# A change to a kernel

A Trainium2 kernel in Tile. Each change is traced through the code before it is run; then its result is given, and at the end why.

## The inputs

From the reference program:

~~~python
D_MODEL = 1024
BATCH = 1
SEQ = 256
DEPTH = 1
POOL_WIDTH = D_MODEL // 2
POOL_WINDOWS = (2, 4, 8, 16)
POOL_GROUPS = len(POOL_WINDOWS)
POOL_GC = POOL_WIDTH // POOL_GROUPS
HEAD_DIM = 64
ATTN_HEADS = (D_MODEL // 2) // HEAD_DIM
ATTN_WIDTH = ATTN_HEADS * HEAD_DIM
MOBA_BLOCK = 256
MOBA_TOPK = 3
QUERY_CHUNK = 64
ROPE_THETA = 500000.0
ROT_DIM = HEAD_DIM // 4
N_BRANCH = 2
IN_WIDTH = 2 * POOL_WIDTH + 4 * ATTN_WIDTH + N_BRANCH * D_MODEL
EPS = 1e-6
DEPTH_2 = 2
CHUNK = 64
Q_BLOCK = 128
N_HEADS_SB = 8
N_HEADS_DIFF = 4
N_HEADS_CHUNK = D_MODEL // HEAD_DIM
D_SB = N_HEADS_SB * HEAD_DIM
D_DIFF = N_HEADS_DIFF * 2 * HEAD_DIM
D_MIX = D_SB + D_DIFF
D_IN_EVEN = 3 * D_SB + 3 * D_DIFF
ROT_DIM_2 = HEAD_DIM // 4
LEFT_CHUNKS = 8
BAND = (LEFT_CHUNKS + 1) * CHUNK
REL_CLIP = 128
N_REL = 2 * REL_CLIP + 1
D_FF_DENSE = 2816
N_EXPERTS = 8
TOP_K = 2
D_FF_EXPERT = 3584
RMS_EPS = 1e-6
N_EVEN = (DEPTH_2 + 1) // 2
N_ODD = DEPTH_2 // 2
F32 = jnp.float32
DEPTH_3 = 2
def setup_inputs(seed=0):
    out = dict(first_inputs(seed))
    for name, value in second_inputs(seed + 1).items():
        if name != "x":
            out[name + "_2"] = value
    for name, value in third_inputs(seed + 2).items():
        if name != "x":
            out[name + "_3"] = value
    return out
def setup_inputs(seed=0):
    import zlib
    import numpy as np
    out = dict(_drawn_inputs(seed))
    spreads = {}
    factors = {'b_ada': 2.69,
     'ev_q_norm_2': 3.016,
     'od_attn_norm_2': 2.671,
     'od_q_norm_2': 3.609,
     'od_k_norm_2': 3.009,
     'nsa_pe_k_3': 64.0,
     'nsa_pe_v_3': 4.875,
     'norm_g_3': 3.029,
     'nsa_w_ck1_3': 4.294,
     'nsa_w_ck2_3': 4.076}
    for name, (base, spread) in spreads.items():
        noise = np.random.default_rng([zlib.crc32(name.encode()), seed]).standard_normal(out[name].shape)
        drawn = base * np.exp(spread * noise) if base else spread * noise
        out[name] = jnp.asarray(drawn.astype(out[name].dtype))
    for name, factor in factors.items():
        out[name] = (out[name] * factor).astype(out[name].dtype)
    return out
~~~

## The kernel

This version passes the check below. Parts that the changes do not touch are left out, as marked.

~~~python
import math
from collections import deque
from contextlib import ExitStack
import numpy as np
import concourse.bass as bass
import concourse.tile as tile
from concourse import mybir
F32 = mybir.dt.float32
F32R = mybir.dt.float32r
BF16 = mybir.dt.bfloat16
I32 = mybir.dt.int32
AF = mybir.ActivationFunctionType
ALU = mybir.AluOpType
AX = mybir.AxisListType.X
# ... lines 15 to 22 stand in the diff
VECS = ["ev_q_norm_2", "ev_k_norm_2", "ev_lambda_q1_2", "ev_lambda_k1_2", "ev_lambda_q2_2", "ev_lambda_k2_2", "ev_subln_2"]
N_ROWS = sum(n for _, n in ROWS)
def rope_cols(pos):
    inv = np.float32(500000.0) ** (-np.arange(0, 16, 2, dtype=np.float32) / np.float32(16))
    ang = pos.astype(np.float32)[:, None] * inv.astype(np.float32)[None, :]
    c, s = np.cos(ang).astype(np.float32), np.sin(ang).astype(np.float32)
    return np.concatenate([c, c], 1), np.concatenate([-s, s], 1)
def shape_constants():
    i = np.arange(128)
    p, f = i[:, None], i[None, :]
    neg = np.float32(NEG)
    z = np.float32(0)
    cst = [
        (p == f).astype(np.float32),
        np.where(p < f, z, neg),
        np.zeros((128, 128), np.float32),
        np.where(f <= p, z, -neg),
        np.zeros((128, 128), np.float32),
        np.where((p < 64) & (f >= 64), -neg, z),
        (p < f).astype(np.float32),
        -(p >= f).astype(np.float32),
        (p <= f).astype(np.float32),
        np.broadcast_to(f, (128, 128)).astype(np.float32),
    ]
    inv = (np.float32(500000.0) ** (-np.arange(0, 16, 2, dtype=np.float32) / np.float32(16))).astype(np.float32)
    cst.append(np.broadcast_to(np.tile(inv, 2)[None], (128, 16)))
    cst = np.ascontiguousarray(np.concatenate(cst, 1), dtype=np.float32)
    band = np.zeros((4, 256, 256), np.float32)
    t = np.arange(256)
    for g, w in enumerate((2, 4, 8, 16)):
        cnt = np.minimum(t + 1, w).astype(np.float32)
        inside = (t[:, None] <= t[None, :]) & (t[:, None] > t[None, :] - w)
        band[g] = np.where(inside, np.float32(1) / cnt[None, :], z) - np.eye(256, dtype=np.float32)
    b0 = band[:, :128, :].transpose(1, 0, 2).reshape(128, 1024)
    b1 = band[:, 128:, 128:].transpose(1, 0, 2).reshape(128, 512)
    band = np.ascontiguousarray(np.concatenate([b0, b1], 1))
    co, si = rope_cols(t)
    rope = np.stack([co, si], 1).reshape(2, 128, 2, 16).transpose(1, 0, 2, 3)
    cend = (i % 32) * 16 + 31
    cc, cs = rope_cols(cend)
    ropec = np.stack([cc, cs], 1)
    c32 = np.arange(32)
    valid = ((c32[None, :] * 16 + 31 <= t[:, None]) & (c32[None, :] < 15)).reshape(2, 128, 32).transpose(1, 0, 2)
    addm = np.where(valid, z, -neg)
    addm[:, :, 15:] = -2 * neg
    rope = np.concatenate([rope.reshape(128, 64), ropec.reshape(128, 32), valid.astype(np.float32).reshape(128, 64),
                           addm.reshape(128, 64)], 1)
    rope = np.ascontiguousarray(rope, dtype=np.float32)
    sel = np.zeros((128, 4, 128), np.float32)
    for g in range(4):
        for r in range(4):
            for c in range(32):
                sel[32 * g + c, g, 32 * r + c] = 1
    return {"cst": cst, "band": band, "rope": rope, "sel4": sel}
class K:
    def __init__(s, ctx, tc, A):
        s.tc, s.nc, s.A = tc, tc.nc, A
        nc = s.nc
        s.cp = ctx.enter_context(tc.tile_pool(name="consts", bufs=1))
        s.ring = ctx.enter_context(tc.tile_pool(name="ring", bufs=1))
        s.st = ctx.enter_context(tc.tile_pool(name="state", bufs=1))
        s.psp = ctx.enter_context(tc.tile_pool(name="psum", bufs=1, space=bass.MemoryType.PSUM))
        nc.scalar.preload_act_table_set("exp_and_others")
        s.nx = 0
        s.ahead = {}
# ... lines 88 to 93 stand in the diff
        v = lambda i: cst[:, i * 128:(i + 1) * 128]
        s.ident, s.strict, s.negtri, s.utri, s.iota = v(0), v(6), v(7), v(8), v(9)
        s.m_causal, s.m_chunk = cst[:, 256:512], cst[:, 512:768]
        rows = s.st.tile([128, 256], F32, tag="sq", name="rows", bufs=2)[:, 0:128]
        nc.sync.dma_start(out=rows[0:N_ROWS, :], in_=A["rows"])
        nc.scalar.dma_start(out=s.ident, in_=A["cst"][:, 0:128])
        s.ones = s.cp.tile([128, 128], F32, name="ones")
        nc.vector.memset(s.ones, 1.0)
        s.negones = s.cp.tile([128, 128], F32, name="negones")
        nc.vector.memset(s.negones, -1.0)
        p = s.ps("tp")
        nc.tensor.transpose(p[:, :N_ROWS], rows[:N_ROWS, :], s.ident[:N_ROWS, :N_ROWS])
        s.cs = s.cp.tile([128, 8, 2], F32R, name="cs")
        nc.vector.tensor_copy(s.cs[:, :, 0], p[:, :8])
        nc.vector.tensor_tensor(out=s.cs[:, :, 1], in0=p[:, :8], in1=s.cs[:, :, 0].bitcast(F32), op=ALU.subtract)
        cols = s.cp.tile([128, N_ROWS], F32, name="cols")
        nc.vector.tensor_copy(cols, p[:, :N_ROWS])
        s.col = {}
        r = 0
        for n, k in ROWS:
            s.col[n] = cols[:, r:r + k]
            r += k
        s.cst = cst
    def more_constants(s):
        nc = s.nc
        nc.sync.dma_start(out=s.cst[:, 128:], in_=s.A["cst"][:, 128:])
        cb = s.cp.tile([128, 4, 128], BF16, name="cb")
        nc.vector.tensor_copy(cb[:, 0:2], s.cst[:, :256].rearrange("p (a b) -> p a b", b=128))
        nc.vector.tensor_copy(cb[:, 2], s.strict)
        nc.vector.tensor_copy(cb[:, 3], s.ones)
        s.idb, s.m_strict, s.before, s.onesb = (cb[:, i] for i in range(4))
    def load_x(s):
        s.x0 = s.newx()
        x0 = s.A["x"].rearrange("a (t p) d -> p (a t) d", p=128)
        for t in range(2):
            s.nc.sync.dma_start(out=s.x0[:, t], in_=x0[:, t])
        return s.x0
    def ps(s, tag):
        return s.psp.tile([128, 512], F32, tag=tag, name="ps_" + tag, bufs={"mm": 4, "dn": 2, "tp": 2}[tag])
    def mm(s, out, lhsT, rhs, start=True, stop=True):
        s.nc.tensor.matmul(out, lhsT, rhs, start=start, stop=stop, skip_group_check=True)
    def newx(s):
        return s.st.tile([128, 2, D], F32, tag="x", name="x", bufs=2)
    def row(s, pool, ap, n, tag, bufs=1):
        t = pool.tile([128, n], F32, tag=tag, name=tag, bufs=bufs)
        s.nc.gpsimd.dma_start(out=t, in_=ap.partition_broadcast(128))
        return t
    def rsqrt(s, pool, a, n, scale, tag, pool_engine=False):
        v = s.nc.vector
        w = pool.tile([128, 4, n], F32, tag=tag, name=tag, bufs=2)
        b, y, q, h = (w[:, i] for i in range(4))
        v.tensor_scalar(b, a, scale, EPS, op0=ALU.mult, op1=ALU.add)
        v.tensor_scalar(y.bitcast(I32), b.bitcast(I32), 1, None, op0=ALU.arith_shift_right)
        v.tensor_scalar(y.bitcast(I32), y.bitcast(I32), -1, 0x5f3759df, op0=ALU.mult, op1=ALU.add)
        if pool_engine:
            v = s.nc.gpsimd
        v.tensor_scalar(h, b, -0.5, None, op0=ALU.mult)
        for _ in range(3):
            v.tensor_tensor(out=q, in0=y, in1=y, op=ALU.mult)
            v.tensor_tensor(out=q, in0=q, in1=h, op=ALU.mult)
            if pool_engine:
                v.tensor_scalar(q, q, 1.5, None, op0=ALU.add)
                v.tensor_tensor(out=y, in0=q, in1=y, op=ALU.mult)
# ... lines 157 to 173 stand in the diff
        out = []
# ... lines 175 to 188 stand in the diff
    def tok_src(s, W, kc, ch, c, w):
        return W[kc * 128:(kc + ch) * 128, c:c + w].rearrange("(k p) n -> p k n", p=128)
    def proj_tok(s, *a, **k):
        for _ in s.proj_tok_g(*a, **k):
            pass
    def proj_feat(s, *a, **k):
        for _ in s.proj_feat_g(*a, **k):
            pass
    def behind(s, *gens):
        s.bg.extend(gens)
    def fill(s, n):
        s.due += n
        while s.due >= 1 and s.bg:
            s.due -= 1
            if next(s.bg[0], s) is s:
                s.bg.popleft()
        if not s.bg:
            s.due = 0
    def flush(s):
        while s.bg:
            s.fill(1)
    def proj_tok_g(s, a, W, c0, n, evac, nt=2, after=None, tail=False):
        ah, al = a
        KC = W.shape[0] // 128
        for c in range(0, n, 512):
            w = min(512, n - c)
            ps = [s.ps("mm") for _ in range(nt)]
            last = tail and c + 512 >= n and KC <= 4
            got, n_ = [], 0
            for kc in range(0, KC, 4):
                ch = min(4, KC - kc)
                got += [(kc + k0, hi, lo) for k0, hi, lo in s.wload(s.tok_src(W, kc, ch, c0 + c, w), ch, w)]
                if last and kc + ch < KC:
                    continue
                for ts in ([(t,) for t in range(nt)] if last else [range(nt)]):
                    for k0, hi, lo in got:
                        ks = range(hi.shape[1])
                        for i, (x, y) in enumerate(((ah, hi), (al, hi), (ah, lo))):
                            for k in ks:
                                for t in ts:
                                    s.mm(ps[t][:, :w], x[:, k0 + k, t * 128:(t + 1) * 128], y[:, k],
                                         start=(k0 == 0 and i == 0 and k == 0),
                                         stop=(k0 + k == KC - 1 and i == 2))
                            n_ += len(ks)
                            if n_ % 4 == 0 and (k0 + k < KC - 1 or i < 2):
                                yield
                    if last:
                        evac(c, w, ts[0], ps[ts[0]][:, :w])
                        yield
                got = []
            if not last:
                for t in range(nt):
                    evac(c, w, t, ps[t][:, :w])
            if after is not None:
                after(c // 128, (c + w) // 128)
            yield
    def proj_feat_g(s, a, W, c0, n, evac):
        ah, al = a
        KC = W.shape[0] // 128
        w = 2048 // KC // 256 * 256
        f = 0
        for c in range(0, n, w):
            for b, hi, lo in s.wload(W[:, c0 + c:c0 + c + w].rearrange("(k p) n -> p k n", p=128), KC, w, by_col=True):
                for o in range(0, hi.shape[2], 128):
                    if f == 0:
                        ps = s.ps("mm").rearrange("p (f t) -> p f t", f=2)
                    for i, (x, y) in enumerate(((ah, hi), (al, hi), (ah, lo))):
# ... lines 256 to 262 left out
    def split(s, hi, lo, src):
        s.nc.scalar.activation(hi, src, AF.Copy)
        s.nc.vector.tensor_tensor(out=lo, in0=src, in1=hi.bitcast(F32), op=ALU.subtract)
    def hl(s, pool, shape, tag, bufs=1):
        tags = tag if isinstance(tag, list) else [tag + "h", tag + "l"]
        return [pool.tile(shape, F32R, tag=e, name=e, bufs=bufs) for e in tags]
    def to_T(s, pool, src, KC, tag, cols=None, shift=None, bufs=1):
        nc = s.nc
        h, l = s.hl(pool, [128, KC, 256], tag, bufs)
        for k in range(0, KC, 2):
            p = s.ps("tp").rearrange("p (f t) -> p f t", f=2)
            for f in range(2):
                for t in range(2):
                    nc.tensor.transpose(p[:, f, t * 128:(t + 1) * 128], src[:, t, (k + f) * 128:(k + f + 1) * 128],
                                        s.ident)
            if cols is None:
                s.split(h[:, k:k + 2], l[:, k:k + 2], p)
                continue
            for f in range(2):
                g = cols[:, k + f:k + f + 1]
                o = h[:, k + f]
                if shift is None:
# ... lines 285 to 293 left out
    def squares(s, x, ss, cols):
        for t in range(2):
            for i, (a, b) in enumerate(cols):
                q = s.st.tile([128, 512], BF16, tag="sq", name="sq", bufs=2)
                s.nc.scalar.activation(q[:, :b - a], x[:, t, a:b], AF.Square, accum_out=ss[:, t, a // 512:a // 512 + 1])
    def rstd(s, ss, pool_engine=False):
        t = s.st.tile([128, 2], F32, tag="ssum", name="ssum", bufs=2)
        s.nc.vector.tensor_tensor(out=t, in0=ss[:, :, 0], in1=ss[:, :, 1], op=ALU.add)
        return s.rsqrt(s.st, t, 2, 1.0 / D, "rs2", pool_engine)
# ... lines 303 to 310 left out
    def fill_T(s, h, x, k0, k1, cols=None, at=0):
        nc = s.nc
        for k in range(k0, k1, 2):
# ... lines 314 to 318 left out
            if cols is None:
# ... lines 320 to 347 left out
    def pairs_T(s, pool, src, n, tag, scale=None):
        o = pool.tile([128, n, 256], F32, tag=tag, name=tag)
        for k in range(0, n, 2):
            p = s.ps("tp").rearrange("p (f t) -> p f t", f=2)
            for f in range(2):
                for t in range(2):
                    s.nc.tensor.transpose(p[:, f, t * 128:(t + 1) * 128], src[:, t, (k + f) * 128:(k + f + 1) * 128],
                                          s.ident)
            if scale is not None:
# ... lines 357 to 360 left out
    def softmax(s, pool, q, k, sums, bias, negated=True, extra=()):
# ... lines 362 to 371 left out
        for t, (a, b) in enumerate(cut):
# ... lines 373 to 377 left out
        for t, (a, b) in enumerate(cut):
# ... lines 379 to 396 left out
    def qk_softmax_pv(s, pl, q, k, v, sums, bias, O, cc, negated=True, extra=()):
# ... lines 398 to 400 left out
    def scaled(s, out, O, ri):
        n = ri.shape[-1]
        s.nc.vector.tensor_tensor(out=out.rearrange("p (h d) -> p h d", h=n), in0=O.rearrange("p (h d) -> p h d", h=n),
                                  in1=ri[:, :, None].to_broadcast([128, n, O.shape[-1] // n]), op=ALU.mult)
    def causal(s):
        return s.m_causal[:, 128:256], s.m_causal
    def block1(s, x, _h, _close):
        nc, A = s.nc, s.A
        with s.tc.tile_pool(name="b1", bufs=1) as pl:
            Wada = A["w_ada"].rearrange("a k n -> (a k) n")
            def mod_rows(c):
                p = s.ps("mm")
                for i in range(2):
                    for k0, hi, lo in s.wload(s.tok_src(Wada, 4 * i, 4, c, 512), 4, 512):
                        for j, y in enumerate((hi, lo)):
                            for k in range(hi.shape[1]):
# ... lines 417 to 426 left out
            for half in range(2):
# ... lines 428 to 433 left out
                if half == 0:
# ... lines 435 to 438 left out
                    xn = pl.tile([128, 2, D], F32, tag="sq", name="xn")
                    nc.vector.tensor_scalar(xn[:, 0], x[:, 0], r[:, 0:1], None, op0=ALU.mult)
                    nc.scalar.activation(xn[:, 1], x[:, 1], AF.Copy, scale=r[:, 1:2])
            for half in range(2):
                with s.tc.high_priority():
                    pc = pcs[half]
                    hs = slice(half * 4, half * 4 + 4)
                    for j in range(2):
                        o = slice(j * 8 + half * 4, j * 8 + half * 4 + 4)
                        nc.vector.tensor_tensor(out=mod[:, o], in0=pc[:, 4 * j:4 * j + 4], in1=s.col["b_ada"][:, o], op=ALU.add)
                    nc.vector.scalar_tensor_tensor(out=G[:, hs], in0=mod[:, 8 + half * 4:12 + half * 4], scalar=1.0,
                                                   in1=s.col["g_norm"][:, hs], op0=ALU.add, op1=ALU.mult)
# ... lines 451 to 481 left out
            O = [s.ps("mm") for _ in range(2)]
# ... lines 483 to 509 left out
            nc.vector.tensor_scalar(psc, s.col["pool_scale"], 0.5, None, op0=ALU.mult)
# ... lines 511 to 528 left out
            gate = s.row(pl, A["b_ada"][0, 2048:3072], D, "v")
# ... lines 530 to 549 left out
            s.proj_feat(yp, A["w_pool_up"].rearrange("a k n -> (a k) n"), 0, D, ev_up(0))
            s.proj_feat(ya, A["w_attn_up"].rearrange("a k n -> (a k) n"), 0, D, ev_up2)
            gf = pl.tile([128, 8], F32, name="gf")
            nc.vector.tensor_tensor(out=gf, in0=s.col["g_final"], in1=s.col["ev_attn_norm_2"], op=ALU.mult)
            gr = s.row(pl, A["g_final"], D, "mb")
            xo = s.newx()
# ... lines 556 to 560 left out
            s.proj_tok(mg, A["w_out"].rearrange("a k n -> (a k) n"), 0, D, ev_out, after=blk, tail=True)
            r0 = cl()
            x1 = s.newx()
            ss1 = s.st.tile([128, 2, 2], F32, tag="ss", name="ss", bufs=2)
            for t in range(2):
                nc.vector.scalar_tensor_tensor(out=x1[:, t], in0=xo[:, t], scalar=r0[:, t:t + 1], in1=gr, op0=ALU.mult,
                                               op1=ALU.mult)
            s.squares(x1, ss1, [(0, 512), (512, 1024)])
            def close():
                r1 = s.rstd(ss1)
                r = s.st.tile([128, 2], F32, name="r01")
                nc.vector.tensor_tensor(out=r, in0=r0, in1=r1, op=ALU.mult)
# ... lines 573 to 577 left out
    def final_norm(s, pl, x, ss, g, tag="grow", bufs=1):
        gr = s.row(pl, g, D, tag, bufs)
        r = s.rstd(ss)
        xo = s.newx()
# ... lines 582 to 597 left out
    def sincos(s):
        nc, A = s.nc, s.A
        with s.tc.tile_pool(name="trig", bufs=1) as pl:
# ... lines 601 to 616 left out
            for bits in (8, 8, 8, 24):
                if bits < 24:
                    e = 2.0 ** (bits - 1 - math.floor(math.log2(rest)))
                    part = math.floor(rest * e) / e
                else:
                    part = float(np.float32(rest))
                rest -= part
                nc.vector.scalar_tensor_tensor(out=a, in0=k, scalar=-part, in1=a, op0=ALU.mult, op1=ALU.add)
# ... lines 625 to 633 left out
    def even_mixer(s, x, h, close):
        nc, A = s.nc, s.A
        s.nP = 4
        with s.tc.tile_pool(name="ev", bufs=1) as pl:
# ... lines 638 to 641 left out
            W = A["ev_w_in_2"].rearrange("a k n -> (a k) n")
# ... lines 643 to 647 left out
            s.proj_tok(h, W, 1536, 1536, ev_qkv)
# ... lines 649 to 673 left out
            def stick_qk(b):
                return s.proj_feat_g(h, W, b * 128, 256, lambda i, p: ev_qk(b + i, p))
            s.behind(s.proj_tok_g(h, W, 1024, 512, lambda c, w, t, p: nc.scalar.activation(
# ... lines 677 to 685 left out
            O = [s.ps("mm") for _ in range(2)]
            def stick(pi):
                po = s.ps("mm")
                for o in (0, 64):
# ... lines 690 to 706 left out
                    w = pl.tile([128, 512], F32, tag="th", name="W", bufs=2)[:, :384]
# ... lines 708 to 712 left out
            def diff(n):
# ... lines 714 to 722 left out
                for t, (a, b) in enumerate(((0, 128), (128, 384))):
# ... lines 724 to 748 left out
            xo = s.newx()
# ... lines 750 to 752 left out
            s.behind(s.proj_tok_g(odf, Wo[512:1024], 0, D, s.residual(x, xo)))
# ... lines 754 to 757 left out
            nh, blk, cl = s.open_norm(s.col["ev_ffn_norm_2"], xo)
            s.proj_tok(osb, Wo[0:512], 0, D, s.residual(xo, xo), after=blk, tail=True)
            return xo, nh, cl
    def dense_ffn(s, x, h, close):
        nc, A = s.nc, s.A
        with s.tc.tile_pool(name="ffn", bufs=1) as pl:
            R = s.row_of(pl, close(), "R")
            Rb = R[:, None, :].to_broadcast([128, 2, 256])
            Wg, Wu, Wd = (A[n].rearrange("a k n -> (a k) n") for n in ("ev_w_gate_2", "ev_w_up_2", "ev_w_down_2"))
            act = s.hl(pl, [128, 22, 256], "act")
            for c in range(0, 22, 2):
# ... lines 769 to 772 left out
                s.proj_feat(h, Wg, c * 128, 256, ev_gate)
# ... lines 774 to 777 left out
                s.proj_feat(h, Wu, c * 128, 256, ev_up)
            xo = s.newx()
            nh, blk, cl = s.open_norm(s.col["od_attn_norm_2"], xo)
            s.proj_tok(act, Wd, 0, D, s.residual(x, xo), after=blk)
            return xo, nh, cl
    def odd_mixer(s, x, h, close):
        nc, A = s.nc, s.A
        with s.tc.tile_pool(name="od", bufs=1) as pl:
            r = close()
            W = A["od_w_qkv_2"].rearrange("a k n -> (a k) n")
# ... lines 788 to 790 left out
            nc.vector.scalar_tensor_tensor(out=gk, in0=s.col["od_q"], scalar=0.125, in1=s.col["od_k"], op0=ALU.mult,
                                           op1=ALU.mult)
            on = pl.tile([128, 2, D], F32, name="on")
            sums = pl.tile([128, 2, 16], F32, name="sums")
            ri = pl.tile([128, 2, 16], F32, name="ri")
            def qk_g(qk, half):
                ev = lambda i: lambda c, w, t, p: nc.scalar.activation(qk[:, t, i], p, AF.Copy, scale=r[:, t:t + 1])
                return [s.proj_tok_g(h, W, i * D + half * 512, 512, ev(i)) for i in range(2)]
            def v_of(half):
                v = pl.tile([128, 2, 512], F32, tag="v", name="v", bufs=2)
                s.proj_tok(h, W, 2 * D + half * 512, 512,
                           lambda c, w, t, p: nc.scalar.activation(v[:, t], p, AF.Copy, scale=r[:, t:t + 1]))
                return v
            def biases(half):
                bias = pl.tile([128, 8, 256], F32, tag="bias", name="bias")
                nc.gpsimd.dma_start(out=bias, in_=bass.AP(tensor=F.tensor, offset=F.offset + half * 8 * 383,
# ... lines 807 to 810 left out
                O = [s.ps("mm") for _ in range(2)]
# ... lines 812 to 824 left out
            xo = s.newx()
# ... lines 826 to 848 left out
            T, after, cl = s.open_moe(pl, xo)
            s.proj_tok(oT, Wo[512:1024], 0, D, s.residual(xo, xo), after=after, tail=True)
            return xo, T, cl
    def open_moe(s, pl, xo):
        nc, A = s.nc, s.A
        gr = s.row(pl, A["od_ffn_norm_2"][0], D, "grow")
        rt = pl.tile([128, 8, 8], F32, name="rt")
        nc.gpsimd.dma_start(out=rt, in_=A["od_router_2"][0].rearrange("(k p) n -> p k n", p=128))
        T = s.hl(s.st, [128, 2, D], "h")
        ss = s.st.tile([128, 2, 2], F32, tag="ss", name="ss", bufs=2)
        pr = s.ps("dn")
        def after(k0, k1):
            cs = slice(k0 * 128, k1 * 128)
            xn = pl.tile([128, 2, 512], F32, tag="v", name="xn", bufs=2)
            for t in range(2):
                nc.vector.tensor_tensor(out=xn[:, t], in0=xo[:, t, cs], in1=gr[:, cs], op=ALU.mult)
                s.split(T[0][:, t, cs], T[1][:, t, cs], xn[:, t])
# ... lines 866 to 879 left out
        return T, after, lambda: (s.rstd(ss), pr)
    def fox(s, x, h, close):
        nc, A = s.nc, s.A
        with s.tc.tile_pool(name="fx", bufs=1) as pl:
# ... lines 884 to 888 left out
            W = A["fox_w_in_3"].rearrange("a k n -> (a k) n")
# ... lines 890 to 894 left out
            def gates():
                p = s.few(pl, h, W[:, 3072:3088], 16)
# ... lines 897 to 912 left out
                for i in range(3):
                    nc.vector.tensor_copy(oh[32 * i:32 * i + 16, :], s.ident[0:16, 0:16])
                    part = pl.tile([16, 256], BF16, tag="part", name="part", bufs=2)
                    nc.vector.tensor_copy(part, nct)
                    nc.vector.tensor_copy(c3[32 * i:32 * i + 16, :], part)
                    if i < 2:
                        nc.vector.tensor_tensor(out=nct, in0=nct, in1=part, op=ALU.subtract)
            qT = pl.tile([128, 8, 256], F32, name="qT")
            kT = pl.tile([128, 8, 256], F32, name="kT")
            v = pl.tile([128, 2, D], F32, name="v")
            y = pl.tile([128, 2, D], F32, name="y")
            zs = pl.tile([128, 2, D], F32, name="zs")
            sums = pl.tile([128, 2, 16], F32, name="sums")
            ri = pl.tile([128, 2, 16], F32, name="ri")
            def project(half):
# ... lines 928 to 932 left out
                return [s.proj_tok_g(h, W, 2 * D + half * 512, 512, lambda c, w, t, p: nc.scalar.activation(
                            v[:, t, hc], p, AF.Copy, scale=r[:, t:t + 1])),
                        s.proj_feat_g(h, W, half * 512, 512, to(qT, Rq)),
                        s.proj_feat_g(h, W, D + half * 512, 512, to(kT, R))]
# ... lines 937 to 942 left out
            for half in range(2):
                hc = slice(half * 512, half * 512 + 512)
                s.behind(*(project(1) if half == 0 else [s.gate_g(pl, h, W, 3088, zs, r)]))
                O = [s.ps("mm") for _ in range(2)]
# ... lines 947 to 961 left out
            return s.gated_out(pl, x, Wo, y, zs, s.col["norm_g_3"][:, 8:16], ("oa", "ob"))
    def few(s, pl, h, W, n):
        (_, hi, lo), = s.wload(W.rearrange("(k p) n -> p k n", p=128), 8, n)
        p = s.ps("tp")
        for i, (a, b) in enumerate(((h[0], hi), (h[1], hi), (h[0], lo))):
# ... lines 967 to 974 left out
    def gate_g(s, pl, h, W, c0, zs, r):
# ... lines 976 to 983 left out
        return s.proj_tok_g(h, W, c0, D, ev)
    def gated_out(s, pl, x, Wo, y, zs, cols, tags):
        nc = s.nc
        xo = s.newx()
        for half in range(2):
# ... lines 989 to 994 left out
            if half == 0:
                s.proj_tok(yT, Wo[0:512], 0, D, s.residual(x, xo))
        if cols is None:
# ... lines 998 to 1003 left out
        s.proj_tok(yT, Wo[512:1024], 0, D, s.residual(xo, xo), after=blk, tail=True)
        return xo, nh, cl
    def compress_g(s, pl, X, pe, w1, w2, out):
# ... lines 1007 to 1013 left out
        Lf = pl.tile([128, 2, D], F32, tag="zs", name="Lf").rearrange("p t d -> p (t d)")[:, 0:960].rearrange(
# ... lines 1015 to 1025 left out
        ph = s.ps("mm")
        for c in range(0, 16, 8):
            for k0, hi, lo in s.wload(w1[c * 128:(c + 8) * 128, :].rearrange("(k p) n -> p k n", p=128), 8, 256):
                for i, (a, b) in enumerate(((L[0], hi), (L[1], hi), (L[0], lo))):
# ... lines 1030 to 1046 left out
    def nsa(s, x, h, close):
        nc, A = s.nc, s.A
        with s.tc.tile_pool(name="ns", bufs=1) as pl:
# ... lines 1050 to 1052 left out
            W = A["nsa_w_in_3"].rearrange("a k n -> (a k) n")
# ... lines 1054 to 1061 left out
            def ev_kv(c, w, t, p):
                for i in range(2):
                    src = p[:, i * 256:(i + 1) * 256].rearrange("p (g d) -> p g d", d=64)[:, :, None, :]
                    o, src = dup[:, t, i], src.to_broadcast([128, 4, 2, 64])
                    if i:
                        nc.vector.tensor_scalar(o, src, r[:, t:t + 1], None, op0=ALU.mult)
                    else:
                        nc.scalar.activation(o, src, AF.Copy, scale=r[:, t:t + 1])
            s.proj_tok(h, W, D, 512, ev_kv)
# ... lines 1071 to 1082 left out
            kc, vc = (pl.tile([128, 2, 64], F32, name="c" + n) for n in "kv")
            q = pl.tile([128, 2, D], F32, name="q")
            kv = pl.tile([128, 2, 2, 512], F32, name="kv")
            s.behind(s.proj_tok_g(h, W, 0, D, lambda c, w, t, p: nc.scalar.activation(
                         q[:, t, c:c + w], p, AF.Copy, scale=rq[:, t:t + 1])),
                     s.proj_tok_g(h, W, 1536, 1024, lambda c, w, t, p: nc.scalar.activation(
                         kv[:, t, c // 512], p, AF.Copy, scale=r[:, t:t + 1])))
            s.fill(6)
            for n, X, o in zip("kv", Xs, (kc, vc)):
# ... lines 1092 to 1097 left out
            nc.vector.tensor_tensor(out=rt[:, 0], in0=kc[:, 0, 0:16], in1=tabc[:, 0], op=ALU.mult)
            nc.vector.tensor_tensor(out=rt[:, 1, 0:8], in0=kc[:, 0, 8:16], in1=tabc[:, 1, 0:8], op=ALU.mult)
            nc.vector.tensor_tensor(out=rt[:, 1, 8:16], in0=kc[:, 0, 0:8], in1=tabc[:, 1, 8:16], op=ALU.mult)
            nc.vector.tensor_tensor(out=kc[:, 0, 0:16], in0=rt[:, 0], in1=rt[:, 1], op=ALU.add)
            nc.vector.tensor_copy(kc[:, 1], kc[:, 0])
            p = s.ps("tp")
            nc.tensor.transpose(p[:, 0:128], kc.rearrange("p a d -> p (a d)"), s.ident)
# ... lines 1105 to 1109 left out
            zs = pl.tile([128, 2, D], F32, name="zs")
            gate = s.gate_g(pl, h, W, 2608, zs, r)
# ... lines 1112 to 1125 left out
            p = s.few(pl, h, W[:, 2560:2608], 48)
# ... lines 1127 to 1140 left out
            y = pl.tile([128, 2, D], F32, name="y")
            def compressed_g():
                for t in range(2):
                    ps = s.ps("mm")
# ... lines 1145 to 1157 left out
                    nc.gpsimd.tensor_tensor(out=Pc, in0=Pc, in1=valid[:, t, None, :].to_broadcast([128, 16, 32]),
                                            op=ALU.mult)
                    yield
                    pt = s.ps("tp")
                    for g in range(4):
                        nc.tensor.transpose(pt[:, g * 128:(g + 1) * 128],
                                            Pc[:, 4 * g:4 * g + 4].rearrange("p h c -> p (h c)"), s.ident)
                    PcT = pl.tile([128, 4, 128], F32, tag="th", name="PcT", bufs=2)
                    nc.scalar.activation(PcT, pt.rearrange("p (g q) -> p g q", g=4), AF.Copy)
                    nc.vector.reciprocal(m[:, 2], m[:, 1])
                    nc.vector.tensor_tensor(out=m[:, 2], in0=m[:, 2], in1=g4[:, t, :, 0], op=ALU.mult)
                    yield
                    for half in range(2):
                        O = s.ps("mm")
                        for j in range(2):
                            g = half * 2 + j
                            s.mm(O[:, j * 256:j * 256 + 256], PcT[:, g], vb[:, g].rearrange("p r d -> p (r d)"))
                        s.scaled(y[:, t, half * 512:half * 512 + 512], O, m[:, 2, half * 8:half * 8 + 8])
                        yield
            sums = [pl.tile([128, 2, 16], F32, name=f"sums{b}") for b in range(2)]
            ri = [pl.tile([128, 2, 16], F32, name=f"ri{b}") for b in range(2)]
            s.bg.clear()
            s.behind(compressed_g())
            for half in range(2):
                for b in range(2):
                    O = [s.ps("mm") for _ in range(2)]
                    for j in range(8):
                        hd = half * 8 + j
                        o, pi, g = hd % 2 * 64, hd // 2, hd // 4
                        vcs = slice(g * 64, g * 64 + 64)
                        s.qk_softmax_pv(pl, qT[o:o + 64, pi], kTs[b][o:o + 64, g],
                                        (vs[b][:, 0, vcs], vs[b][:, 1, vcs]),
                                        [sums[b][:, t, hd:hd + 1] for t in range(2)], s.causal(), O,
                                        slice(j * 64, j * 64 + 64))
                        s.fill(1.6 if half == b == 0 else 0.5)
                    if half == b == 0:
                        s.flush()
                        s.behind(gate)
                    hh = slice(half * 8, half * 8 + 8)
                    nc.vector.reciprocal(ri[b][:, :, hh], sums[b][:, :, hh])
                    for t in range(2):
                        nc.vector.tensor_tensor(out=ri[b][:, t, hh], in0=ri[b][:, t, hh], in1=g4[:, t, hh, b + 1],
                                                op=ALU.mult)
                        tmp = pl.tile([128, 512], F32, tag="th", name="tmp", bufs=2)
                        s.scaled(tmp, O[t], ri[b][:, t, hh])
                        yy = y[:, t, half * 512:half * 512 + 512]
                        nc.gpsimd.tensor_tensor(out=yy, in0=yy, in1=tmp, op=ALU.add)
            s.flush()
            xo, _, ss = s.gated_out(pl, x, Wo, y, zs, None, ("q", "kv"))
            return s.final_norm(pl, xo, ss, A["final_g_3"][0] if A["final_g_3"].shape[0] == 1 else A["final_g_3"], "X",
                                2), None, None
    def moe(s, x, T, close):
# ... lines 1210 to 1215 stand in the diff
            io = s.iota[:, None, 0:8].to_broadcast([128, 2, 8])
            oh = pl.tile([128, 2, 2, 8], F32, name="oh")
            m = pl.tile([128, 2, 2], F32, name="mtop")
            w = pl.tile([128, 2, 8], F32, name="wtop")
            fi = pl.tile([128, 2], F32, name="fi")
            for j in range(2):
                nc.vector.tensor_reduce(out=m[:, j], in_=lg, axis=AX, op=ALU.max)
                mb = m[:, j, :, None].to_broadcast([128, 2, 8])
                nc.vector.tensor_tensor(out=w, in0=lg, in1=mb, op=ALU.is_lt)
                nc.vector.scalar_tensor_tensor(out=w, in0=w, scalar=16.0, in1=io, op0=ALU.mult, op1=ALU.add)
                nc.vector.tensor_reduce(out=fi, in_=w, axis=AX, op=ALU.min)
                nc.vector.tensor_tensor(out=oh[:, j], in0=io, in1=fi[:, :, None].to_broadcast([128, 2, 8]),
                                        op=ALU.is_equal)
                if j == 0:
                    nc.vector.scalar_tensor_tensor(out=lg, in0=oh[:, 0], scalar=NEG, in1=lg, op0=ALU.mult, op1=ALU.add)
            selt = pl.tile([128, 2, 8], BF16, name="selt")
            nc.vector.tensor_tensor(out=selt, in0=oh[:, 0], in1=oh[:, 1], op=ALU.add)
            pp = s.ps("mm")
            s.mm(pp[:, 0:16], s.before, selt.rearrange("p t e -> p (t e)"), stop=False)
            for t in range(2):
                s.mm(pp[:, 8 + 8 * t:24], s.onesb, selt[:, t, None, :].to_broadcast([128, 2 - t, 8]), start=False,
                     stop=t == 1)
            slot = pl.tile([128, 2, 8], F32, name="slot")
            nc.vector.scalar_tensor_tensor(out=slot, in0=pp[:, 0:16].rearrange("p (t e) -> p t e", t=2), scalar=1.0,
                                           in1=selt, op0=ALU.add, op1=ALU.mult)
            nc.vector.tensor_scalar(slot, slot, -1.0, None, op0=ALU.add)
            mc = pl.tile([128, 1], F32, name="mc")
            nc.vector.tensor_reduce(out=mc, in_=pp[:, 16:24], axis=AX, op=ALU.max)
            mi = pl.tile([1, 1], I32, name="mi")
            nc.vector.tensor_copy(mi, mc[0:1, :])
            gt = pl.tile([128, 2, 2], F32, name="gt")
            nc.vector.tensor_tensor(out=gt[:, 1], in0=m[:, 1], in1=m[:, 0], op=ALU.subtract)
            nc.scalar.activation(gt[:, 1], gt[:, 1], AF.Exp)
            s.tc.keep_in_program_order(nc.scalar.preload_act_table_set("silu_and_others"))
            nc.vector.tensor_scalar(gt[:, 0], gt[:, 1], 1.0, None, op0=ALU.add)
            nc.vector.reciprocal(gt[:, 0], gt[:, 0])
            nc.vector.tensor_tensor(out=gt[:, 1], in0=gt[:, 1], in1=gt[:, 0], op=ALU.mult)
            cr = pl.tile([128, 2, 8, 2], F32, name="cr")
            g_ = lambda j: gt[:, j, :, None].to_broadcast([128, 2, 8])
            nc.vector.tensor_tensor(out=cr[:, :, :, 0], in0=oh[:, 0], in1=g_(0), op=ALU.mult)
            nc.vector.tensor_tensor(out=w, in0=oh[:, 1], in1=g_(1), op=ALU.mult)
# ... lines 1257 to 1274 stand in the diff
        def gather(pair):
            Pe = pl.tile([128, 2, 256], F32R, tag="Pe", name="Pe")
            for e in range(2):
                for t in range(2):
                    nc.vector.tensor_scalar(Pe[:, t, e * 128:(e + 1) * 128], s.iota,
                                            slot[:, t, 2 * pair + e:2 * pair + e + 1], None, op0=ALU.is_equal)
            xg = s.hl(pl, [128, 8, 256], "xg")
            for k in range(0, 8, 2):
                for i in range(2):
                    p = s.ps("tp").rearrange("p (f t) -> p f t", f=2)
                    for f in range(2):
                        for t in range(2):
                            s.mm(p[:, f], T[i][:, t, (k + f) * 128:(k + f + 1) * 128], Pe[:, t], start=t == 0,
                                 stop=t == 1)
                    if i == 0:
                        nc.scalar.activation(xg[0][:, k:k + 2], p, AF.Copy)
                    else:
                        nc.vector.tensor_copy(xg[1][:, k:k + 2], p)
            Pf = Pe.bitcast(F32)
            pc = s.ps("tp")
            for e in range(2):
                for t in range(2):
                    s.mm(pc[:, 2 * e:2 * e + 2], Pf[:, t, e * 128:(e + 1) * 128], cr[:, t, 2 * pair + e],
                         start=t == 0, stop=t == 1)
            cw = pl.tile([128, 2, 2], F32, tag="cw", name="cw", bufs=2)
            nc.vector.tensor_copy(cw, pc[:, 0:4].rearrange("p (e c) -> p e c", e=2))
            PT = pl.tile([128, 2, 256], F32R, tag="PTe", name="PTe", bufs=2)
            p = s.ps("tp")
            for e in range(2):
                for t in range(2):
                    nc.tensor.transpose(p[:, e * 256 + t * 128:e * 256 + t * 128 + 128],
                                        Pf[:, t, e * 128:(e + 1) * 128], s.ident)
            nc.scalar.activation(PT, p.rearrange("p (e t) -> p e t", e=2), AF.Copy)
            return xg, cw, PT
        def gate_up(pair, e, c, xg, cw, act):
            ex = 2 * pair + e
            xe = [a[:, :, e * 128:e * 128 + 128] for a in xg]
            rs = cw[:, e, 1:2]
            sg = pl.tile([128, 512], F32, tag="sg", name="sg", bufs=2)
            s.proj_tok(xe, Wg[ex], c, 512, lambda c_, w, t, p: nc.scalar.activation(sg, p, AF.Silu, scale=rs), nt=1)
            def ev_up(c_, w, t, p):
                nc.vector.scalar_tensor_tensor(out=sg, in0=p, scalar=rs, in1=sg, op0=ALU.mult, op1=ALU.mult)
                pt = s.ps("tp")
                for f in range(4):
                    nc.tensor.transpose(pt[:, f * 128:(f + 1) * 128], sg[:, f * 128:(f + 1) * 128], s.ident)
                s.split(act[0], act[1], pt.rearrange("p (f t) -> p f t", f=4))
            s.proj_tok(xe, Wu[ex], c, 512, ev_up, nt=1)
        pend, pairs, out = deque(), {}, {}
        def down(pair, e, c, act):
            ex = 2 * pair + e
            _, cw, PT = pairs[pair]
            if c == 0:
                out["pd"] = [s.ps("dn") for _ in range(2)]
                if e == 0:
# ... lines 1329 to 1340 stand in the diff
                o = ys[0][:, e, j * 512:(j + 1) * 512]
                nc.scalar.activation(o, pd[j], AF.Copy, scale=cw[:, e, 0:1])
                nc.vector.scalar_tensor_tensor(out=ys[1][:, e, j * 512:(j + 1) * 512], in0=pd[j],
                                               scalar=cw[:, e, 0:1], in1=o.bitcast(F32), op0=ALU.mult,
                                               op1=ALU.subtract)
            if e == 1:
                out["late"] = PT, ys
        def scatter(PT, ys, blk=None):
            for j in range(2):
                for t in range(2):
                    p = s.ps("tp")
                    for e in range(2):
                        for i in range(2):
                            s.mm(p, PT[:, e, t * 128:(t + 1) * 128], ys[i][:, e, j * 512:(j + 1) * 512],
                                 start=(e == 0 and i == 0), stop=(e == 1 and i == 1))
                    xs = x[:, t, j * 512:(j + 1) * 512]
                    nc.vector.tensor_tensor(out=xs, in0=p, in1=xs, op=ALU.add)
                if blk is not None:
                    blk(4 * j, 4 * j + 4)
        pairs[0] = gather(0)
        for pair in range(4):
            for e in range(2):
                for c in range(0, 3584, 512):
                    act = s.hl(pl, [128, 4, 128], "act", 3)
                    gate_up(pair, e, c, *pairs[pair][:2], act)
                    pend.append((pair, e, c, act))
                    if "late" in out:
                        scatter(*out.pop("late"))
                    if len(pend) > 2:
                        if e == 1 and c == 3072 and pair < 3:
                            pairs[pair + 1] = gather(pair + 1)
                        down(*pend.popleft())
        while pend:
            down(*pend.popleft())
        if cols is None:
            scatter(*out["late"])
            return x, None, None
        nh, blk, cl = s.open_norm(cols, x)
        scatter(*out["late"], blk)
        return x, nh, cl
STAGES = ("b1", "ev", "ffn", "od", "moe", "fox", "nsa")
def body(ctx, tc, A, stages=STAGES):
    s = K(ctx, tc, A)
    s.constants()
    x = None
    if stages[0] != "b1":
        x = s.load_x()
        s.more_constants()
    if "ev" in stages and "b1" not in stages:
        s.sincos()
    h = close = None
    first = stages[0]
    if first == "moe":
        pl = ctx.enter_context(tc.tile_pool(name="mz", bufs=1))
# ... lines 1395 to 1397 left out
    elif first != "b1":
        c = {"ev": s.col["ev_attn_norm_2"], "ffn": s.col["ev_ffn_norm_2"], "od": s.col["od_attn_norm_2"],
             "fox": s.col["norm_g_3"][:, 0:8], "nsa": s.col["norm_g_3"][:, 8:16]}[first]
# ... lines 1401 to 1424 left out
def kernel(**inputs):
# ... lines 1426 to 1429 left out
    A = {n: nc.dram_tensor(n + "_dram", a.shape, mybir.dt.from_np(a.dtype), kind="ExternalInput").ap()
         for n, a in arrays.items()}
    A["out"] = nc.dram_tensor("out_0_dram", (1, S, D), F32, kind="ExternalOutput").ap()
# ... lines 1433 to 1437 left out
~~~

## The check

Each version is built for the chip and then run in the instruction-level simulator with its race detector on. The run must end, and the outputs must be finite and agree with the reference within bounds. A version can fail by a data race, a semaphore race, a deadlock, NaN or inf, wrong values, a read of memory that it has not written, or a refusal by the build. The simulator fills memory that was never written with NaN and refuses most reads of bytes that still belong to an earlier tile. Tile gives a tile its slot at its first write; tiles of one tag take their slots in the order in which the code first writes them, while other ready work may be reordered; a deadlock over slots is found when the kernel is built. The race detector takes semaphore waits and drains, with what follows from them, as order. Queue order serves between TensorE's matmuls and transposes, except in the row-tile case below; on another engine it does not order a compute instruction's write after an earlier compute instruction's read, whatever the distance. It also counts as data races, when nothing orders them, two engines on one PSUM bank and 32-partition quadrant, reads included; two matmuls from different row tiles of one tiling mode into one bank and quadrant; and two Pool instructions in which different Q7 cores both read or both write the same 16 partitions, the cores being counted from each operand's start partition. A wait on an engine's compute instruction covers its earlier compute instructions. Most reads of SBUF or PSUM bytes last written under another tensor's name are refused, padding included.

## Change 1, to the kernel above

~~~diff
--- before.py
+++ after.py
@@ -15,8 +15,8 @@
 D = 1024
 S = 256
 EPS = 1e-6
-N_RAW = 7
-N_HL = 4
+N_RAW = 6
+N_HL = 5
 NEG = -1e30
 ROWS = [("c", 8), ("b_ada", 24), ("g_final", 8), ("g_norm", 8), ("pool_scale", 4), ("ev_attn_norm_2", 8), ("ev_ffn_norm_2", 8),
         ("od_attn_norm_2", 8), ("od_ffn_norm_2", 8), ("norm_g_3", 16), ("od_q", 1), ("od_k", 1)]
@@ -88,6 +88,7 @@
         s.bg, s.due = deque(), 0
         s.nP = 3
         s.spare = False
+        s.ready, s.slots = {}, deque([None])
     def constants(s):
         nc, A = s.nc, s.A
         cst = s.cp.tile([128, 1296], F32, name="cst")
@@ -157,17 +158,24 @@
             else:
                 v.scalar_tensor_tensor(out=y, in0=q, scalar=1.5, in1=y, op0=ALU.add, op1=ALU.mult)
         return y
-    def wraw(s, src, a, b, raw=None):
+    def wraw(s, src, a, b):
         key = (src.tensor.name, src.offset)
         if key in s.ahead:
             return s.ahead.pop(key)
-        raw = s.ring.tile([128, 2048], F32, tag="raw", name="raw", bufs=N_RAW) if raw is None else raw
+        slot = s.slots[0]
+        s.slots.rotate(-1)
+        raw = s.ring.tile([128, 2048], F32, tag="raw", name="raw", bufs=N_RAW) if slot is None else slot()
         v = raw[:, :a * b].rearrange("p (a b) -> p a b", a=a)
         s.nc.sync.dma_start(out=v, in_=src)
         return v
-    def prefetch(s, src, a, b, raw=None):
-        s.ahead[(src.tensor.name, src.offset)] = s.wraw(src, a, b, raw)
+    def prefetch(s, src, a, b):
+        s.ahead[(src.tensor.name, src.offset)] = s.wraw(src, a, b)
+    def presplit(s, src, a, b):
+        s.ready[(src.tensor.name, src.offset)] = s.wload(src, a, b)
     def wload(s, src, a, b, by_col=False):
+        key = (src.tensor.name, src.offset)
+        if key in s.ready:
+            return s.ready.pop(key)
         raw = None if s.spare else s.wraw(src, a, b)
         n = max(1, a * b // 1024)
         da, db = (a, b // n) if by_col else (a // n, b)
@@ -175,14 +183,13 @@
         for i in range(n):
             at = slice(i * db, i * db + db) if by_col else slice(i * da, i * da + da)
             cut = lambda z: z[:, :, at] if by_col else z[:, at]
-            v = lambda tag, dt: s.ring.tile([128, 1024], dt, tag=tag, name=tag, bufs=N_HL)[:, :da * db].rearrange(
-                "p (a b) -> p a b", a=da)
+            shape = lambda z: z[:, :da * db].rearrange("p (a b) -> p a b", a=da)
             if s.spare:
-                part = v("lo", F32)
+                part = shape(s.part())
                 s.nc.sync.dma_start(out=part, in_=cut(src))
             else:
                 part = cut(raw)
-            hi, lo = v("hi", F32R), v("lo", F32R)
+            hi, lo = (shape(s.ring.tile([128, 1024], F32R, tag=e, name=e, bufs=N_HL)) for e in ("hi", "lo"))
             s.split(hi, lo, part)
             out.append((at.start, hi, lo))
         return out
@@ -1210,6 +1217,10 @@
         nc, A = s.nc, s.A
         with s.tc.tile_pool(name="moe", bufs=1) as pl:
             r, pr = close()
+            more = lambda: pl.tile([128, 2048], F32, tag="more", name="more", bufs=2)
+            spare = lambda: s.newx().rearrange("p a b -> p (a b)")
+            s.slots = deque([spare] + [more] * 2 + [None] * N_RAW)
+            s.part = lambda: pl.tile([128, 1024], F32, tag="part", name="part")
             lg = pl.tile([128, 2, 8], F32, name="lg")
             for t in range(2):
                 nc.vector.tensor_scalar(lg[:, t], pr[:, t * 8:t * 8 + 8], r[:, t:t + 1], None, op0=ALU.mult)
@@ -1257,18 +1268,22 @@
             nc.vector.tensor_tensor(out=cr[:, :, :, 0], in0=cr[:, :, :, 0], in1=w, op=ALU.add)
             nc.vector.tensor_copy(cr[:, :, :, 1], r[:, :, None].to_broadcast([128, 2, 8]))
             Wg, Wu = A["od_we_gate_2"][0], A["od_we_up_2"][0]
-            first = [(W, c, kc) for c in range(0, 1024, 512) for W in (Wg, Wu) for kc in (0, 4)]
-            for i, (W, c, kc) in enumerate(first + [(Wg, 1024, 0)]):
-                s.prefetch(s.tok_src(W[0], kc, 4, c, 512), 4, 512, s.newx().rearrange("p a b -> p (a b)") if i == 0 else None)
+            first = [s.tok_src(W[0], kc, 4, c, 512) for c in range(0, 1536, 512) for W in (Wg, Wu) for kc in (0, 4)]
+            for i, src in enumerate(first[:10]):
+                s.prefetch(src, 4, 512)
+                if i == 0:
+                    s.presplit(src, 4, 512)
             most = nc.values_load(mi[0:1, 0:1], min_val=0, max_val=256,
                                   skip_runtime_bounds_check_because="a count of at most 256 tokens")
             with s.tc.If(most > 128):
-                keep, s.ahead, s.spare = s.ahead, {}, True
+                keep, s.ahead, s.ready, s.spare = (s.ahead, s.ready), {}, {}, True
                 slot2 = pl.tile([128, 2, 8], F32, name="slot2")
                 nc.vector.tensor_scalar(slot2, slot, -128.0, None, op0=ALU.add)
                 s.experts(pl, x, T, slot2, cr)
-                s.ahead, s.spare = keep, False
-            return s.experts(pl, x, T, slot, cr, s.col["norm_g_3"][:, 0:8])
+                (s.ahead, s.ready), s.spare = keep, False
+            done = s.experts(pl, x, T, slot, cr, s.col["norm_g_3"][:, 0:8])
+            s.slots = deque([None])
+            return done
     def experts(s, pl, x, T, slot, cr, cols=None):
         nc, A = s.nc, s.A
         Wg, Wu, Wd = (A[n][0] for n in ("od_we_gate_2", "od_we_up_2", "od_we_down_2"))
@@ -1329,12 +1344,12 @@
                     out["ys"] = s.hl(pl, [128, 2, D], "ys")
             pd, ys = out["pd"], out["ys"]
             for f in range(0, 4, 2):
-                r0 = c + f * 128
-                for k, hi, lo in s.wload(Wd[ex, r0:r0 + 256, :].rearrange("(k p) n -> p k n", p=128), 2, D):
+                b0 = c // 128 + f
+                for k, hi, lo in s.wload(Wd[ex, b0 * 128:b0 * 128 + 256, :].rearrange("(k p) n -> p k n", p=128), 2, D):
                     for i, (a, b) in enumerate(((act[0], hi), (act[1], hi), (act[0], lo))):
                         for j in range(2):
-                            s.mm(pd[j], a[:, f + k], b[:, 0, j * 512:(j + 1) * 512], start=(r0 + k == 0 and i == 0),
-                                 stop=(r0 + k == 3329 and i == 2))
+                            s.mm(pd[j], a[:, f + k], b[:, 0, j * 512:(j + 1) * 512], start=(b0 + k == 0 and i == 0),
+                                 stop=(b0 + k == 27 and i == 2))
             if c < 3072:
                 return
             for j in range(2):
~~~

### Trace

1. The diff, in order.
 - `N_RAW` 7 to 6, `N_HL` 4 to 5: ring tags raw, hi, lo.
 - `s.ready`, `s.slots` are new state; `deque([None])` is the default.
 - `wraw`/`prefetch` lose `raw`; `wraw` takes its tile from a rotating list. `presplit` stores the finished hi/lo of one source, and `wload` returns it on a key match.
 - `wload`: the spare path loads into `s.part()` instead of an F32 tile of tag lo.
 - `moe`: tag more (2 × [128,2048] F32), tag part ([128,1024] F32), tag x as a spare; ten prefetches, one of them presplit; save and restore of `ahead` and `ready` around the `If`.
 - `down`: start and stop are counted in blocks of 128 rows.

2. Flags in `down`. `wload(..., 2, D)` gives n = 2, da = 1, so k is 0 or 1. First trip: c = 0, f = 0, so b0 = 0, and `b0 + k == 0 and i == 0` is true only for k = 0. At f = 2, b0 = 2. Middle trip c = 512: b0 is 4 or 6, neither flag. Last: c = 3072, f = 2, b0 = 26, k = 1, sum 27, stop with i = 2. The old form had 3328 + 1 = 3329. Both j set their own bank's flags at the same trips as before. The rows `b0 * 128:b0 * 128 + 256` equal `r0:r0 + 256`. Closed.

3. Rotation outside `moe`. `slot = s.slots[0]` is None and rotating one element changes nothing, so raw is taken from the ring. Whether a left-out caller still passes a fourth argument to `prefetch` cannot be read; no printed caller does.

4. Rotation in `moe`. The list is [spare, more, more, None × 6], nine long. Prefetch i = 0 takes spare; 1 and 2 take more; 3 to 8 take six raw tiles; i = 9 takes spare again. Is `newx` available twice? Tag x has two slots, and x itself stays live because `scatter` adds into it. Source 0 takes the other slot. `presplit` then calls `wload`: the key is not in `ready`, `s.spare` is False, `wraw` pops `ahead`, and both halves are split at once. Those splits are the last readers of source 0's raw tile. The second `newx` therefore waits on splits that precede it in the code, and nothing in them waits on it. Slots come from a free pool, so x's long life does not stop the other slot from cycling. No cycle.

5. Key match. Sources are `tok_src(W[0], kc, 4, c, 512)`; `gate_up` calls `proj_tok(xe, Wg[ex], c, 512)`, whose inner c is 0, so it asks `tok_src(W, kc, 4, c, 512)` with ex = 0. Name and offset agree. The order is Wg kc 0, kc 4, Wu kc 0, kc 4 for c = 0 and 512, then Wg twice for 1024: ten keys, as in `first[:10]`. Source 0 comes from `ready`, with starts 0 and 2 and hi of [128,2,512], which is what `wload` would return. No key is left over.

6. First unprefetched load: Wu, c = 1024, kc 0. After ten rotations the head is the first more. Its tenant is source 1, already split for c = 0. The next takes source 2's, then raw for source 3 onwards. `down` for c = 0 comes after `gate_up` for c = 1024, and continues the same cycle. A middle cycle: the spare comes back nine `wraw` calls later, and its tenant, source 9, was split before Wu of c = 1024. Every `wload` splits immediately, so tiles are released in the order of loading. There is no wait on a later consumer.

7. Count check of the passing code: its list had nine entries, one in `newx`, so eight raw tiles for seven slots. The eighth DMA could only follow a split of an earlier prefetch, after the `If`; nothing in the `If` needs it and it may be scheduled later. In the new version no prefetch needs a consumer beyond the `If`: source 9 needs only the presplit.

8. The `If`. `ready` holds two hi and two lo tiles across it, leaving three of five in each tag. Is three enough? A `wload` makes two pairs; in `proj_tok_g` the products of the first pair come before those of the second, and `got = []` follows each kc group. A fourth pair waits only on matmuls of the oldest pair, whose operands are already loaded. `down` also uses pairs one at a time. Enough. Raw, more and x tiles are not allocated inside: `s.spare` bypasses `wraw`. `keep` restores both dictionaries, so the conditional `experts` cannot consume presplit tiles that the later call needs, and with the branch untaken the tiles were written before it.

9. Tag part, one slot: `part = shape(s.part())`, DMA of `cut(src)`, then `split` reads it on ScalarE and VectorE. For [4,512], da = 2, db = 512: all 1024 columns are written. For Wd, da = 1, db = 1024: again all. The next DMA waits for both readers under Tile's tracking. Dtypes: hi and lo are F32R, part is F32, the same operands as before. No unwritten byte is read.

10. Bytes of the spare: `newx().rearrange("p a b -> p (a b)")` is [128,2048], and the DMA fills all 2048 columns for [4,512] and [2,1024] sources. All reads go through the same tile. Closed.

11. ScalarE tables: `presplit` adds Copy activations near `preload_act_table_set("silu_and_others")`. The Trainium skill, ScalarE: Activation LUTs, says copy is filler in every set, so either side of the load is right.

12. Space during `moe`, per partition.
 - Ring: 6 × 8192 + 2 × 5 × 4096 = 90112, unchanged in total.
 - Consts: 5184 + 512 + 512 + 64 + 416 + 1024 = 7712.
 - State, printed: x 16384, h 16384, sq 2048, small tiles about 300: 35116.
 - Moe: Pe 2048, xg 16384, PTe 4096, sg 4096, act 12288, ys 16384, more 16384, part 4096, together 75776, plus about 770 of small tiles: 76546.
 
 Sum 209486. The Trainium skill, SBUF, gives about 208 KiB usable, 212992 bytes. About 3500 bytes remain. The od pool, whose `with` has ended, does not count. Left-out state or constant tiles (the sincos tables, `open_norm`) could use part of that; rope tables of this kernel's shapes take several hundred bytes. The printed sum fits; the margin is the thin point.

13. After `moe`: `s.slots = deque([None])` comes after `experts`, so no `more` tile is asked of a closed pool. In fox, `newx` needs the slot of the last spare, whose splits lie in the finished expert loop. `s.part` is called only with `s.spare` true, which is restored to False.

14. Weighing. Flags, keys, shapes and cycling all close. The riskiest new access is the repeated `newx` tile beside the live x; it closes at `s.presplit(src, 4, 512)`, which frees source 0's slot before i = 9, and later at the immediate `s.split(hi, lo, part)`. The remaining doubt is a space refusal from tiles in left-out lines, and a left-out prefetch burst that fitted seven raw slots but not six. The forecast is that the version passes.

Verdict before the run: it passes the check (chance of passing: 79 in 100).

### Result

The version deadlocked.

~~~text
DeadlockException: Deadlock detected!
Tile raw_16035 (needed by I-16036, InstDMACopy from kernel.py::169) is waiting for a slot of tag 'raw' (without tag= or offset=, a tile's tag is its name) of pool 'ring' (bufs=6); all of that tag's slots are held by raw_6384, raw_6386, raw_6388, raw_6390, raw_6392, raw_6394.
Tile x_16181 (needed by I-16182, InstDMACopy from kernel.py::169) is waiting for a slot of tag 'x' (without tag= or offset=, a tile's tag is its name) of pool 'state' (bufs=2); all of that tag's slots are held by x_5196, x_6396.
Tile hi_6483 (needed by I-6405, BassTileConditionalBlock from kernel.py::1278) is waiting for a slot of tag 'hi' (without tag= or offset=, a tile's tag is its name) of pool 'ring' (bufs=5); only 2 of that tag's slots are held (by hi_6372, hi_6376), but this control-flow block can't start until as many are free as its body uses.
Tile more_15979 (needed by I-15980, InstDMACopy from kernel.py::169) is waiting for a slot of tag 'more' (without tag= or offset=, a tile's tag is its name) of pool 'moe' (bufs=2); all of that tag's slots are held by more_6380, more_6382.
If the tiles on a line above must be live at the same time, raise bufs= for their tag or give some of them another tag.
  line 1448, in kernel: with tile.TileContext(nc) as tc:
~~~

## Trying a fix

The decisive line is the third: the block at line 1278, `with s.tc.If(most > 128):`, needs more free slots of tag hi than it has. `s.presplit(src, 4, 512)` runs before the block and holds hi_6372 and hi_6376 for `gate_up` after it, so three of `N_HL = 5` are free. The body loads many pairs and would take all five, and the block starts only with its whole share free. The tag lo has the same shape. The raw, more and x waits follow: their tenants are prefetches split after the block. The repair tried here keeps hi and lo empty across the block. Separate presplit tiles need 16384 bytes, over the trace's margin; a smaller ring would cut the depth the change adds. Presplitting right after the block needs neither.

~~~diff
--- before.py
+++ after.py
@@ -1270,8 +1270,6 @@
             Wg, Wu = A["od_we_gate_2"][0], A["od_we_up_2"][0]
             first = [s.tok_src(W[0], kc, 4, c, 512) for c in range(0, 1536, 512) for W in (Wg, Wu) for kc in (0, 4)]
-            for i, src in enumerate(first[:10]):
+            for src in first[:10]:
                 s.prefetch(src, 4, 512)
-                if i == 0:
-                    s.presplit(src, 4, 512)
             most = nc.values_load(mi[0:1, 0:1], min_val=0, max_val=256,
                                   skip_runtime_bounds_check_because="a count of at most 256 tokens")
@@ -1282,4 +1280,5 @@
                 s.experts(pl, x, T, slot2, cr)
                 (s.ahead, s.ready), s.spare = keep, False
+            s.presplit(first[0], 4, 512)
             done = s.experts(pl, x, T, slot, cr, s.col["norm_g_3"][:, 0:8])
             s.slots = deque([None])
~~~

No hi or lo tile is then held across the block, so its five of each can come free. The tenth prefetch now waits for the x slot that the presplit frees after the block; nothing in the block needs it, as with the eighth raw tile for seven slots in the passing kernel. Restored `s.ahead` supplies source 0. Byte totals do not move. Remaining risks are a space refusal hidden so far, with about 3500 bytes counted as spare, and left-out prefetches. Chance of passing: 81 in 100.

The patched version passed the check.

The run confirms that moving the presplit behind the block removes the deadlock; the patched version was not run on a chip. The patch cures the fault, and `N_HL = 5` and all ten prefetch calls stay. It gives up splitting source 0 before the block, and with it the tenth load's free x slot there. The cause's "their tenants are prefetches split after the block" is false of x_5196, likely the live `x`. That the body takes all five slots is inferred; with two of the five held, the message shows only that it uses more than three.

## Why change 1 failed

The rule that decides stands in the message: a conditional block "can't start until as many are free as its body uses". Its body is scheduled as one unit, so the releases inside it do not count towards its start. In the passing kernel, `prefetch` kept raw and x tiles across the block, none of which the body asks for, and left `hi` and `lo` alone.

On a chip. The build stops while the instructions are being ordered, so no program exists and nothing reaches a chip.

The trace in hindsight. Step 8 is the false step. It noted that `ready` "holds two hi and two lo tiles across it, leaving three of five in each tag", then closed with "Enough". It assumed that slots inside the block are granted one at a time, so that a fourth pair need wait only for the oldest pair's matmuls. The body's whole use of a tag should have been set against the free slots at the entry.

The printed code supplied both sides: `bufs=N_HL` shared inside and outside, and `keep, s.ahead, s.ready, s.spare = (s.ahead, s.ready), {}, {}, True`, which puts the release after the block. Step 8 read that line only as protection against wrong consumption. The exact start condition appears only in the message.

Step 14's claim that cycling closes falls with step 8. Its named risk, the second `newx`, was not the cause: x_6396 already holds a slot in the message. In the patched version that tile's load has to wait for the later presplit, and the run still passes.

To carry over. When a change keeps a tile live across a conditional block, compare the free slots of its tag at the block's entry with the number of further slots that the whole body asks for of that tag, not with what one iteration needs. If too few are free and the tile's last reader comes after the block, write the tile after the block too, or give it and the body separate tags.
